# Transformer block with gated sequence mixer, pooling and 32-expert top-4 routing

A Trainium2 kernel in Tile, and a series of changes to it. Each change is traced through the code, then its result is given.

The mixer normalises 512 tokens, runs its projections as float32r high and low parts on the PE, and writes residual rows to `yd` and normalised rows to `h2d`. The `moe` part then walks `g["way"]`: for each expert, `gp` gathers blocks of 32 tokens, the PE multiplies them by streamed weights into the `gub` banks, DVE and Activation apply the gated nonlinearity, and the PE multiplies by the down weights. Blocks 0 and 1 of experts 0 to 30 share a pair bank, `dbps[e % 2]`, which `scatter_all` scales into `yp` and adds into `yd` by an accumulating indirect DMA, while the weight matmuls of blocks 2 and 3 run only when the expert's token count passes 64 and 96. The last expert is finished by the step list `FIN`, which also normalises and stores the output. Semaphores derived from recorded tile accesses order the engines, with explicit help from `tc.issue_after`, `tc.keep_in_program_order` and `tc.declare_no_dep`.

## The inputs

The reference program's inputs, by name, type and shape:

~~~text
x: float32 [1, 512, 1024]
norm1_g: float32 [1, 1024]
w_in: float32 [1, 1024, 2568]
ig_b: float32 [1, 4]
fg_b: float32 [1, 4]
conv_w: float32 [1, 4, 1024]
head_norm_g: float32 [1, 512]
pool_w: float32 [1, 4, 128, 128]
pool_scale: float32 [1, 512]
w_out: float32 [1, 1024, 1024]
norm2_g: float32 [1, 1024]
w_router: float32 [1, 1024, 32]
b_router: float32 [1, 32]
w_gate: float32 [1, 32, 1024, 1024]
b_gate: float32 [1, 32, 1024]
w_up: float32 [1, 32, 1024, 1024]
b_up: float32 [1, 32, 1024]
w_down: float32 [1, 32, 1024, 1024]
b_down: float32 [1, 32, 1024]
normf_g: float32 [1024]
~~~

## The kernel

This version passes the check below. Parts that the changes do not touch are left out, as marked.

~~~python
from contextlib import ExitStack
import concourse.bass as bass
import concourse.tile as tile
from concourse import mybir
from concourse.masks import make_identity
from concourse._compat import with_exitstack
F32 = mybir.dt.float32
FR = mybir.dt.float32r
BF = mybir.dt.bfloat16
F16 = mybir.dt.float16
I32 = mybir.dt.int32
U32 = mybir.dt.uint32
AF = mybir.ActivationFunctionType
OP = mybir.AluOpType
AX = mybir.AxisListType
PSUM = bass.MemoryType.PSUM
DRAM = bass.MemoryType.DRAM
S, D = 512, 1024
NT = S // 128
NK = D // 128
H, DH = 4, 128
NE = 32
WINDOWS = (2, 4, 8, 16)
EPS = 1e-5
LIMIT = 7.0
ALPHA = 1.702
NB = 4
BIG = 4096
RING = 5
NRAW = 2
YS = 5
WARM = (5, 4, 10)
LN = 0
FIN = "D2 D0 D1 D3 s0 f0 s1 f1 s2 f2 s3 f3 E3 E2 a3 q3 a2 n3 m3 p3 E0 q2 n2 m2 p2 a0 E1 q0 n0 m0 p0 a1 q1 n1 m1 p1"
RD = 2
ENDM = ("PE", "DVE", "Activation", "Pool")
HA = (False, False)
DBG = {}
CA = 2
PB = 2
MAN = ()
ME = (0,)
@with_exitstack
def tile_block(ctx, tc, x, norm1_g, w_in, ig_b, fg_b, conv_w, head_norm_g, pool_w, pool_scale,
               w_out, norm2_g, w_router, b_router, w_gate, b_gate, w_up, b_up, w_down, b_down,
               normf_g, out):
    nc = tc.nc
    pe, act, dve, gp, sp = nc.tensor, nc.scalar, nc.vector, nc.gpsimd, nc.sync
    def dump(name, ap):
        if name in DBG:
            sp.dma_start(DBG[name], ap)
    const = ctx.enter_context(tc.tile_pool(name="const", bufs=1))
    dram = ctx.enter_context(tc.tile_pool(name="dram", bufs=1, space=DRAM))
    h2d = dram.tile([S * 4, 256], F32, name="h2d")
    yd = dram.tile([S * 4, 256], F32, name="yd")
    md = dram.tile([H, S], F32, name="md")
    ident = const.tile([128, 128], F32, name="ident")
    iota_e = const.tile([128, NE], F32, name="iota_e")
    iota_eb = const.tile([128, 128], F16, name="iota_eb")
    tok4 = const.tile([128, NT], F32, name="tok4")
    qbig = const.tile([128, 1], F32, name="qbig")
    def iotas(pool):
        for dst, pattern, base, mult in ((iota_e, [[1, NE]], 0, 0), (iota_eb, [[16, 32], [1, 4]], 0, 0),
                                         (tok4, [[512, NT]], -BIG, 4)):
            i = pool.tile([128, 128], I32, name="iota_i", tag="iota_i", bufs=4)[:, :dst.shape[1]]
            gp.iota(i, pattern=pattern, base=base, channel_multiplier=mult)
            gp.tensor_copy(dst, i)
        i2 = pool.tile([128, 128], I32, name="iota_j", tag="iota_j", bufs=1)[:, :1]
# ... lines 69 to 71 left out
    gates_k = const.tile([128, NT, 4], F32, name="gates_k")
    v8 = const.tile([128, NT, 8], F32, name="v8")
    ebk = const.tile([128, NT, 4], F32, name="ebk")
    sfk = const.tile([128, NT, 4], I32, name="sfk")
    gi = const.tile([128, NE * NB], I32, name="gi")
    gs = const.tile([128, NE * NB], F32, name="gs")
    cnt = const.tile([1, NE + 1], I32, name="cnt")
    nhalf = const.tile([128, 4], F32, name="nhalf")
    gp.memset(nhalf, -0.5)
    nsq = const.tile([128, 4], F32, name="nsq")
    def rstd_of(pool, src, junk, to=None):
        ssq = pool.tile([128, 1], F32, name="ssq", tag="ssq", bufs=2) if to is None else to[:, 0:1]
        act.activation(junk, src, AF.Square, accum_out=ssq)
        r = pool.tile([128, 1], F32, name="rs", tag="rs", bufs=2) if to is None else to[:, 1:2]
        gp.tensor_scalar(r, ssq, 1.0 / D, EPS, op0=OP.mult, op1=OP.add)
        gp.tensor_tensor(r, r, nhalf[:, 0:1], op=OP.pow)
        return r
    wsrc = [w[0].rearrange("e (p c) f -> e p c f", c=8) for w in (w_gate, w_up, w_down)]
    chunks = []
# ... lines 91 to 97 left out
    def load_chunks(n, held=(False, False), rest=None):
        for _ in range(n):
            i = state[0]
            if i >= len(chunks):
                return
            state[0] += 1
            kind, e, j = key = chunks[i]
            pool, tag = slots[i % len(slots)]
            w = W[key] = pool.tile([128, 4, D], F32, name=tag, tag=tag, bufs=1)
            def load(half, w=w, kind=kind, e=e, j=j):
                if held[half]:
                    tc.keep_in_program_order(gp.memset(w[:, 2 * half, 0:1], 0.0))
                c = 2 * j if kind == "gu" else 4 * j + 2 * half
                sp.dma_start(w[:, 2 * half:2 * half + 2], wsrc[half if kind == "gu" else 2][e, :, c:c + 2, :])
            if kind == "d" and rest is None and i < len(chunks) - 1 and not any(held):
                sp.dma_start(w, wsrc[2][e, :, 4 * j:4 * j + 4, :])
                continue
            load(0)
            if rest is not None or i == len(chunks) - 1:
                (final if rest is None else rest).append(load)
            else:
                load(1)
    def ring_tile():
        assert state[0] >= len(chunks)
        pool, tag = slots[state[0] % len(slots)]
        state[0] += 1
        return pool.tile([128, 4, D], F32, name=tag, tag=tag, bufs=1)
    def open_pool(name, side):
        return ctx.enter_context(tc.tile_pool(name=name, bufs=1, side=side))
    def open_ring(n, side=None):
        pool = open_pool("ring", side)
        slots.extend((pool, f"wr{i}") for i in range(n))
# ... lines 130 to 135 left out
def mixer(tc, nc, ctx, g):
    pe, act, dve, gp, sp = nc.tensor, nc.scalar, nc.vector, nc.gpsimd, nc.sync
    const, wp, ident, rstd_of, x, md = (g[k] for k in ("const", "wp", "ident", "rstd_of", "x", "md"))
    w_in, w_out, load_chunks, open_pool = (g[k] for k in ("w_in", "w_out", "load_chunks", "open_pool"))
    cx = ExitStack()
    pp = cx.enter_context(tc.tile_pool(name="mxp", bufs=1, space=PSUM))
    mc = cx.enter_context(tc.tile_pool(name="mc", bufs=1))
    ones_bf = mc.tile([128, 128], BF, name="ones_bf")
# ... lines 144 to 146 left out
    upper = mc.tile([128, 128], BF, name="upper")
    gp.affine_select(upper, ones_bf, pattern=[[1, 128]], compare_op=OP.is_gt, fill=0.0, base=0,
                     channel_multiplier=-1)
    masks = mc.tile([128, NT, NE], BF, name="masks")
    ci = ExitStack()
    mx = ci.enter_context(tc.tile_pool(name="mx", bufs=1))
    ip = ci.enter_context(tc.tile_pool(name="ip", bufs=1))
    cv = ExitStack()
    av = cv.enter_context(tc.tile_pool(name="av", bufs=1))
    def bank(tag, bufs):
        return pp.tile([128, 512], F32, name=tag, tag=tag, bufs=bufs)
    hhi = ip.tile([128, NK, S], FR, name="hhi")
    hlo = ip.tile([128, NK, S], FR, name="hlo")
    wraw = wp.tile([128, NRAW, D], F32, name="wraw", tag="wraw")
    whi = wp.tile([128, 4, D], FR, name="whi", tag="whi")
    wlo = wp.tile([128, 4, D], FR, name="wlo", tag="wlo")
    hm = wp.tile([128, NT, 512], F32, name="hm", tag="hm")
    turn = {"raw": 0, "split": 0}
    def piece(src, to=None):
        i = turn["raw"] = (turn["raw"] + (to is None)) % NRAW
        rv = (wraw[:, i] if to is None else to).rearrange("p (k n) -> p k n", k=src.shape[1])
        sp.dma_start(rv, src)
        return rv
    def split(rv, low=dve):
        i = turn["split"] = (turn["split"] + 1) % 4
        h3 = whi[:, i].rearrange("p (k n) -> p k n", k=rv.shape[1])
        l3 = wlo[:, i].rearrange("p (k n) -> p k n", k=rv.shape[1])
        act.activation(h3, rv, AF.Copy)
        low.tensor_tensor(l3, rv, h3.bitcast(F32), op=OP.subtract)
        return h3, l3
    def rows_piece(col, i, to=None):
        return piece(w_in[0, i * 256:(i + 1) * 256, col:col + 512].rearrange("(k p) n -> p k n", p=128), to)
    def cols_piece(col):
        return piece(w_in[0, :, col:col + 128].rearrange("(k p) n -> p k n", p=128))
    vs = av.tile([128, NT, H, 130], F32, name="vs")
    n1 = tc.tile_pool(name="n1", bufs=1)
    np_ = n1.__enter__()
    xt = [np_.tile([128, D], F32, name=f"x{t}") for t in range(NT)]
    ldx = lambda t: sp.dma_start(xt[t], x[0, t * 128:(t + 1) * 128, :])
    g1r = np_.tile([1, D], F32, name="g1r")
    sp.dma_start(g1r, g["norm1_g"])
    ones = np_.tile([1, 128], F32, name="ones")
# ... lines 189 to 197 left out
    wg_raw = np_.tile([128, NK, 8], F32, name="wg_raw")
    sp.dma_start(wg_raw, w_in[0, :, 2048:2056].rearrange("(k p) n -> p k n", p=128))
    igb = mx.tile([H, 2], F32, name="igb")
    sp.dma_start(igb[:, 0:1], g["ig_b"].rearrange("l h -> h l"))
    sp.dma_start(igb[:, 1:2], g["fg_b"].rearrange("l h -> h l"))
    prow = np_.tile([128, 128], F32, name="prow")
# ... lines 204 to 209 left out
    wg = np_.tile([128, NK, 100], FR, name="wg")
    gp.memset(wg.bitcast(F32), 0.0)
    cT = mx.tile([128, NT, 36], F32, name="cT")
    pcols = mc.tile([128, 48], F32, name="pcols")
    g["iotas"](np_)
    def moving(ws, t, ps, ks=range(NK)):
        sl = slice(t * 128, (t + 1) * 128)
        for k in ks:
            hi, lo = ws[k // 2]
            pe.matmul(ps, hhi[:, k, sl], hi[:, k % 2, :], start=(k == 0), stop=False)
            pe.matmul(ps, hhi[:, k, sl], lo[:, k % 2, :], start=False, stop=False)
            pe.matmul(ps, hlo[:, k, sl], hi[:, k % 2, :], start=False, stop=(k == NK - 1))
    def stationary(w, ps):
        hi, lo = w
        for k in range(NK):
            pe.matmul(ps, hi[:, k, :], hhi[:, k, :], start=(k == 0), stop=False)
            pe.matmul(ps, hi[:, k, :], hlo[:, k, :], start=False, stop=False)
            pe.matmul(ps, lo[:, k, :], hhi[:, k, :], start=False, stop=(k == NK - 1))
    def scale(t):
        junk = np_.tile([128, D], F32, name="junk", tag="junk", bufs=1)
        r = rstd_of(np_, xt[t], junk)
        for half in range(2):
            cs = slice(half * 512, (half + 1) * 512)
            dve.scalar_tensor_tensor(xt[t][:, cs], xt[t][:, cs], r, g1b[half], op0=OP.mult, op1=OP.mult)
# ... lines 234 to 242 left out
    def evac(t, tr):
        for half in range(2):
            ks, sl = slice(half * 4, half * 4 + 4), slice(t * 128, (t + 1) * 128)
            act.activation(hhi[:, ks, sl], tr[half], AF.Copy)
            dve.tensor_tensor(hlo[:, ks, sl], tr[half], hhi[:, ks, sl].bitcast(F32), op=OP.subtract)
    def store_v(t, ps):
        act.activation(vs[:, t, :, 0:128], ps.rearrange("p (h d) -> p h d", h=H), AF.Copy)
# ... lines 250 to 294 left out
    at = at_ctx.enter_context(tc.tile_pool(name="at", bufs=1))
    ig, z, y, u = (hm[0:H, j, :] for j in range(4))
    r, m = (at.tile([128, S], F32, name=n, tag="mb", bufs=2)[0:H] for n in "rm")
    cm = at.tile([36, S], F32, name="cm")
# ... lines 299 to 321 left out
    def columns():
        ps = bank("ms", 2)
        for t in range(NT):
            pe.transpose(ps[:, t * 36:(t + 1) * 36], cm[:, t * 128:(t + 1) * 128], ident[:36, :36])
        dve.tensor_copy(cT.rearrange("p t c -> p (t c)"), ps[:, :NT * 36])
    offs = [0, 512, 896, 1152]
    def warm(n, ps):
        for _ in range(n):
            pe.matmul(ps, ones_bf, ones_bf[:, None, :].to_broadcast([128, 4, 128]), start=True, stop=True)
    def conv(half, h):
# ... lines 332 to 335 left out
        a = at.tile([128, S], F32, name="ca", tag="ca", bufs=CA)
# ... lines 337 to 339 left out
        sg = at.tile([128, S], F32, name=f"qk{half}", tag=f"qk{half}", bufs=2)
# ... lines 341 to 346 left out
    def decay(h):
        mb = at.tile([128, S], F32, name="mb", tag="mb", bufs=2)
        act.dma_start(mb, md[h].partition_broadcast(128))
        P = at.tile([128, 1280], F32, name="P", tag="P", bufs=PB)
# ... lines 351 to 365 left out
    def values(h, P):
        st = at.tile([128, NT, 6], F32, name="st", tag="st", bufs=2)
        mv = at.tile([128, NT, 2], F32, name="mv", tag="mv", bufs=2)
        den = at.tile([128, NT], F32, name="den", tag="den", bufs=2)
# ... lines 370 to 383 left out
        r = at.tile([128, NT], F32, name="rr", tag="rr", bufs=2)
        sc = at.tile([128, NT], F32, name="sc", tag="sc", bufs=2)
        nb = at.tile([128, NT], F32, name="nb", tag="nb", bufs=2)
# ... lines 387 to 400 left out
    def ogate(t):
        if t == 0:
            ops["w"] = [split(rows_piece(1536, i)) for i in range(4)]
        ops[t] = bank("acc", 3) if t < 3 else bank("sc", 1)
        moving(ops["w"], t, ops[t])
# ... lines 406 to 432 left out
    ym = yp.tile([128, 8, S], F32, name="ym", tag="ym")
    po_ctx = ExitStack()
    po = po_ctx.enter_context(tc.tile_pool(name="po", bufs=1))
    plw = po.tile([128, 4, 128], F32, name="plw")
    act.dma_start(plw, g["pool_w"][0].rearrange("g c d -> c g d"))
    rc = po.tile([128, 16], F32, name="rc")
    rci = po.tile([128, 16], I32, name="rci")
# ... lines 440 to 442 left out
    def gate_sigmoid(t):
        og = ym[:, 4 + t, :]
        act.activation(og, ops[t], AF.Sigmoid)
        dve.tensor_tensor(hm[:, t, :], og, hm[:, t, :], op=OP.mult)
    def gate_out(t):
        sl = slice(t * 128, (t + 1) * 128)
        ps = bank("tr", 2)
        for h in range(H):
            pe.transpose(ps[:, h * 128:(h + 1) * 128], hm[:, t, h * 128:(h + 1) * 128], ident)
        act.activation(ym[:, 0:4, sl], ps.rearrange("p (h s) -> p h s", h=H), AF.Copy)
    def pool_in(i):
# ... lines 454 to 457 left out
        up = po.tile([128, 16 + S], F32, name="up", tag="up", bufs=1)
# ... lines 459 to 461 left out
        while sh < wn:
            nx = po.tile([128, 16 + S], F32, name="pw", tag="pw", bufs=2)
# ... lines 464 to 469 left out
        e = po.tile([128, 16], F32, name="pe_", tag="pe_", bufs=2)
# ... lines 471 to 473 left out
    def pool_out(i, pl):
        ps = bank("ms", 2)
        pe.matmul(ps, plw[:, i, :], pl, start=True, stop=True)
        act.activation(ym[:, 4 + i, :], ps, AF.Copy)
# ... lines 478 to 492 left out
    rp = cx.enter_context(tc.tile_pool(name="op", bufs=1, side="right"))
    xr = {}
    def residual(t):
        xr[t] = rp.tile([128, D], F32, name="xr", tag="xr", bufs=2)
        sp.dma_start(xr[t], x[0, t * 128:(t + 1) * 128, :])
    g2b = rp.tile([128, D], F32, name="g2b")
    brb = rp.tile([128, NE], F32, name="brb")
    wr = rp.tile([128, NK, NE], F32, name="wr")
    def early():
        sp.dma_start(g2b, g["norm2_g"][0].partition_broadcast(128))
        sp.dma_start(wr, g["w_router"][0].rearrange("(k p) e -> p k e", p=128))
        sp.dma_start(brb, g["b_router"][0].partition_broadcast(128))
        gp.tensor_tensor(wr, wr, pcols[:, 36:44, None].to_broadcast([128, NK, NE]), op=OP.mult)
# ... lines 506 to 508 left out
    R = {t: {} for t in range(NT)}
    small = lambda t: bank("ms", 2) if t < 2 else bank("acc", 3)
    def add(t, nh):
        o, x1 = R[t], xr[t]
        if nh == 0:
            o["ms"] = rp.tile([128, 2], F32, name="ms", tag="msq", bufs=2)
        cs = slice(nh * 512, (nh + 1) * 512)
        dve.tensor_tensor(x1[:, cs], x1[:, cs], o["acc"][nh], op=OP.add)
        act.activation(o["acc"][nh], x1[:, cs], AF.Square, scale=D ** -0.5, accum_out=o["ms"][:, nh:nh + 1])
    def turn_(t, nh):
        o, x1 = R[t], xr[t]
        hT = o["hT", nh] = (rp.tile([128, 4, 128], F32, name="hT", tag="hT", bufs=1) if t < 3 else
# ... lines 521 to 527 left out
    def rstd(t):
        o = R[t]
        r = o["r"] = rp.tile([128, 1], F32, name="r", tag="r", bufs=2)
        gp.tensor_scalar(r, o["ms"][:, 0:1], o["ms"][:, 1:2], EPS, op0=OP.add, op1=OP.add)
        gp.tensor_tensor(r, r, g["nhalf"][:, 0:1], op=OP.pow)
    def weigh(t, js, whole=False):
        ic = lambda z, j: z[:, j * 256:(j + 1) * 256].rearrange("p (i c) -> p i c", c=8)
        if 0 in js:
            R[t]["h2"] = rp.tile([128, 4, 8, 32], F32, name="h2", tag="h2", bufs=2)
# ... lines 537 to 542 left out
    def norm(t):
        h2 = R[t]["h2"].rearrange("p j c i -> p (j c i)")
        act.activation(h2, h2, AF.Copy, scale=R[t]["r"])
    def store_x(t):
        act.dma_start(rows(g["yd"], t), xr[t])
    def store_h(t):
        act.dma_start(rows(g["h2d"], t), R[t]["h2"].rearrange("p j c i -> p (j c i)"))
    def logits(t, ks):
        o = R[t]
        if 0 in ks:
            o["lg"] = small(t)[:, :NE]
        for k in ks:
            pe.matmul(o["lg"], o["hT", k // 4][:, k % 4, :], wr[:, k, :], start=(k == 0), stop=(k == NK - 1))
    def best(t, fill=None):
        o, fill = R[t], fill or (lambda: None)
        lg = rp.tile([128, NE], F32, name="lg", tag="lg", bufs=2)
# ... lines 559 to 563 left out
        i8 = rp.tile([128, 8], U32, name="i8", tag="i8", bufs=2)
# ... lines 565 to 567 left out
        o["oh"] = rp.tile([128, 4, NE], F32, name="oh", tag="oh", bufs=2)
# ... lines 569 to 571 left out
    def count(t):
        o = R[t]
        o["rank"] = small(t)[:, :NE]
        pe.matmul(o["rank"], upper, masks[:, t, :], start=True, stop=(t == 0))
        for tb in range(t):
            pe.matmul(o["rank"], ones_bf, masks[:, tb, :], start=False, stop=(tb == t - 1))
    def place(t):
        o = R[t]
        dve.tensor_tensor(o["oh"], o["oh"], o["rank"][:, None, :].to_broadcast([128, 4, NE]), op=OP.mult)
        rk, bi = (rp.tile([128, 4], I32, name=n, tag=n, bufs=2) for n in ("rk", "bi"))
# ... lines 582 to 586 left out
        o["s"] = rp.tile([128, 4, 32], F16, name="ohs", tag="ohs", bufs=2)
        o["e"] = rp.tile([128, 4, 128], F16, name="rh", tag="rh", bufs=1)
        dve.tensor_tensor(o["s"], iota_e[:, None, :].to_broadcast([128, 4, 32]),
                          sfk[:, t, :, None].to_broadcast([128, 4, 32]), op=OP.is_equal)
    def mark(t, k):
        dve.tensor_scalar(R[t]["e"][:, k, :], iota_eb, ebk[:, t, k:k + 1], tok4[:, t:t + 1],
                          op0=OP.is_equal, op1=OP.mult)
    def enlist(t):
        o = R[t]
        for k in range(4):
            for q in range(4):
                pe.matmul(lists[q * 32:(q + 1) * 32, :128], o["s"][:, k, :], o["e"][:, k, :],
                          start=(t == 0 and k == 0), stop=(t == NT - 1 and k == 3))
    def wpiece(k):
        return split(piece(w_out[0, k * 128:(k + 1) * 128, :].rearrange("(k p) n -> p k n", k=1)))
    yst = wp.tile([128, 4, 2, 256], FR, name="yst", tag="hm")
    yst = [yst[:, i] for i in range(4)] + [rp.tile([128, 2, 256], FR, name=f"ys{i}") for i in range(YS - 4)]
    turn["y"] = 0
    def ysplit(k, t0):
        i = turn["y"] = (turn["y"] + 1) % YS
        hi, lo = yst[i][:, 0], yst[i][:, 1]
        y = ym[:, k, t0 * 128:t0 * 128 + 256]
        col = pcols[:, 44 + k:45 + k] if k < 4 else pcols[:, 28 + k:29 + k]
        act.activation(hi, y, AF.Copy, scale=col)
        dve.scalar_tensor_tensor(lo, y, col, hi.bitcast(F32), op0=OP.mult, op1=OP.subtract)
        return hi, lo
    def project(w, y, k, t, ps, halves=(0, 1)):
        hi, lo = (z[:, 0, :] for z in w)
        yhi, ylo = (z[:, t % 2 * 128:t % 2 * 128 + 128] for z in y)
        for nh in halves:
            cs = slice(nh * 512, (nh + 1) * 512)
            pe.matmul(ps[nh], yhi, hi[:, cs], start=(k == first), stop=False)
            pe.matmul(ps[nh], yhi, lo[:, cs], start=False, stop=False)
            pe.matmul(ps[nh], ylo, hi[:, cs], start=False, stop=(k == last))
    ws, ys = {}, {}
    orders = {0: (0, 1, 2, 3, 7, 6, 5, 4), 2: (7, 6, 5, 4, 0, 1, 2, 3)}
# ... lines 623 to 641 left out
        def proj(t, nh):
            for k in held:
                project(ws[k], ys[k], k, t, ps[t], (nh,))
# ... lines 645 to 667 left out
    xgt = g["xgt"] = wp.tile([128, 8, 256], F32, name="xgt", tag="wraw")
# ... lines 669 to 720 left out
    par_ = wp.tile([128, 2048], FR, name="par", tag="hm")
    par = g["par"] = par_[:, 0:1536].rearrange("p (k n) -> p k n", k=2)
    g["spare"] = par_[:, 1536:2048].rearrange("p (k n) -> p k n", k=4)
    braw = xgt[:, 4:7].rearrange("p i n -> p (i n)")
    act.activation(par[:, 0], braw, AF.Copy)
    gp.tensor_tensor(par[:, 1], braw, par[:, 0].bitcast(F32), op=OP.subtract)
    dve.tensor_scalar(gi, lists[:, :128], qbig, None, op0=OP.add)
# ... lines 728 to 730 left out
def moe(tc, nc, ctx, g):
    pe, act, dve, gp, sp = nc.tensor, nc.scalar, nc.vector, nc.gpsimd, nc.sync
    const, ident = (g[k] for k in ("const", "ident"))
    gi, gs, cnt, h2d, yd, sfk, ebk, gates_k, v8, iota_e, iota_eb = (
# ... lines 735 to 739 left out
    with tc.tile_pool(name="mo", bufs=1) as mo, tc.tile_pool(name="mop", bufs=1, space=PSUM) as pp:
        gub = [pp.tile([128, 512], F32, name=f"gub{b}") for b in range(NB)]
        dbp, dbq = (pp.tile([128, 512], F32, name=n) for n in ("dbp", "dbq"))
        db = [dbp[:, 0:256], dbq[:, 256:512], gub[2][:, 0:256], gub[3][:, 0:256]]
        gb = pp.tile([128, 512], F32, name="gb")
        yb = pp.tile([128, 512], F32, name="yb")
        dbps = [dbp, yb]
        gbs = mo.tile([128, 512], F32, name="gbs")
        selh, selq = g["spare"][:, 0:2], g["spare"][:, 2:4]
        yp = mo.tile([128, 512], F32, name="yp")
        gip = mo.tile([128, NE], I32, name="gip")
        gsp = mo.tile([128, NE], F32, name="gsp")
        ydp = yd.rearrange("(r k) w -> r (k w)", k=2)
        XT, AT, GR = {}, {}, {}
        scat = []
        def gather_block(e, b):
            return gp.indirect_dma_start(out=xg[b], out_offset=None, in_=h2d,
                                         in_offset=bass.IndirectOffsetOnAxis(
                                             ap=gi[:, e * NB + b:e * NB + b + 1], axis=0),
                                         bounds_check=S * 4 - 1, oob_is_err=False)
        def gather(e, between=None):
            gather_block(e, 0)
            i = gather_block(e, 1)
            if between:
                between()
            with tc.issue_after(i.ins):
                GR[e] = gp.value_load(cnt[0:1, e:e + 1], min_val=0, max_val=S)
            with tc.If(GR[e] > 64):
                gather_block(e, 2)
                with tc.If(GR[e] > 96):
                    gather_block(e, 3)
            if e == 0:
                g["rest"][0](1)
        def select(e, k):
            act.activation(selq[:, k].rearrange("p (q i) -> p q i", q=4),
                           ident[:, 4 * e:4 * e + 4, None].to_broadcast([128, 4, 32]), AF.Copy)
        def xpose(e):
            XT[e] = []
            for b in range(NB):
                t = mo.tile([128, 256], F32, name=f"xt{b}", tag=f"xt{b}", bufs=2) if b < 3 else xgt[:, 4]
                i = dve.transpose(t, xg[b])
                if b:
                    tc.keep_in_program_order(i)
                XT[e].append(t)
        def each(e, mm):
            if e == NE - 1:
                for b in (2, 0, 1, 3):
                    some(e, mm, b, range(8))
                return
            with tc.If(CR[e] > 64):
                mm(e, (2,), range(8))
                with tc.If(CR[e] > 96):
                    mm(e, (3,), range(8))
            mm(e, (0, 1), range(8))
        def some(e, mm, b, cs):
            with tc.If(CR[e] > 32 * b) if b > 1 else ExitStack():
                mm(e, (b,), cs)
        def bias(k, ps, c0, c1, alone=True):
            with tc.issue_after(last[0]) if last and alone else ExitStack():
                for part in range(2):
                    i = pe.matmul(ps, selq[:, k], par[:, part, c0:c1], start=(part == 0), stop=(part == 1 and alone))
            if not last:
                last[:] = [i.ins]
        def gu_mm(e, blocks, cs):
            for c in cs:
                w = W["gu", e, c // 2].rearrange("p (g c) f -> p g c f", g=2)
                for b in blocks:
                    for q in range(4):
                        i = pe.matmul(gub[b][q * 32:(q + 1) * 32, :], XT[e][b][:, c * 32:(c + 1) * 32],
                                  w[:, :, c % 2, q * 256:(q + 1) * 256], start=(c == 0), stop=(c == 7))
                    if b == 1:
                        last[:] = [i.ins]
        def act_blocks(e):
            ts, sgs = {}, {}
            def bound(b):
                t = ts[b] = mo.tile([128, 512], F32, name="t", tag="t", bufs=4)
                dve.tensor_tensor(t, gub[b], gbs, op=OP.add)
                dve.tensor_scalar(t[:, 0:256], t[:, 0:256], LIMIT, None, op0=OP.min)
                sg = sgs[b] = mo.tile([128, 256], F32, name="sg", tag="sy", bufs=5)
                act.activation(sg, t[:, 0:256], AF.Sigmoid, scale=ALPHA)
                dve.tensor_scalar(t[:, 256:], t[:, 256:], LIMIT, -LIMIT, op0=OP.min, op1=OP.max)
            def product(b):
                swiglu(dve, ts[b], sgs[b])
                AT[e, b] = (mo.tile([128, 256], F32, name=f"at{b}", tag=f"at{b}", bufs=2) if b < 3
                            else xgt[:, 6 + e % 2])
                dve.transpose(AT[e, b].rearrange("p (c s) -> p c s", c=8), sgs[b].rearrange("p (i c) -> p c i", c=8))
            if e < NE - 1:
                for b in (2, 3, 0, 1):
                    bound(b)
                for b in (2, 3, 0, 1):
                    product(b)
            else:
                bound(2)
                bound(0)
                product(2)
                bound(1)
                product(0)
                bound(3)
                product(1)
                product(3)
        def quarter(e, b):
            return db[b] if e == NE - 1 else dbq[:, (b - 2) * 256:(b - 1) * 256]
        def halves(e):
            for k in range(2):
                act.activation(selh[:, k].rearrange("p (h i) -> p h i", h=2),
                               ident[:, 4 * e + k:4 * e + k + 3:2, None].to_broadcast([128, 2, 64]), AF.Copy)
        def pair_mm(e, cs):
            dbp = dbps[e % 2]
            if 0 in cs:
                for k in range(2):
                    for part in range(2):
                        pe.matmul(dbp[:, k * 256:(k + 1) * 256], selh[:, k], par[:, part, 512:768],
                                  start=(k == 0 and part == 0), stop=False)
            for c in cs:
                w = W["d", e, c // 4]
                for h in range(2):
                    for b in range(2):
                        r = (2 * h + b) * 32
                        i = pe.matmul(dbp[r:r + 32, :], AT[e, b][:, c * 32:(c + 1) * 32],
                                      w[:, c % 4, h * 512:(h + 1) * 512], start=False, stop=(c == 7))
            last[:] = [i.ins]
        def d_mm(e, blocks, cs):
            if e < NE - 1 and blocks == (0, 1):
                return pair_mm(e, cs)
            if 0 in cs:
                for b in blocks:
                    bias(1, quarter(e, b), 512, 768, False)
            for c in cs:
                w = W["d", e, c // 4]
                for b in blocks:
# ... lines 870 to 873 left out
                    if b == 1:
                        last[:] = [i.ins]
        def y_block(e, b):
            y = xgt[:, 5] if b == 3 else mo.tile([128, 256], F32, name="y", tag="sy", bufs=5)
            act.activation(y, quarter(e, b), AF.Copy, scale=gs[:, e * NB + b:e * NB + b + 1])
            return y
        def pairs():
            for q in range(4):
                sl, b = slice(q * 32, (q + 1) * 32), q % 2
                dve.tensor_scalar(gip[sl], gi[sl, b::NB], 1, None, op0=OP.arith_shift_right)
                dve.tensor_copy(gsp[sl], gs[sl, b::NB])
        def softmax():
            nv = mo.tile([128, NT], F32, name="nv")
            sm = mo.tile([128, NT], F32, name="sm")
            dve.tensor_scalar(nv, v8[:, :, 0], -1.0, None, op0=OP.mult)
            for t in range(NT):
                act.activation(gates_k[:, t, :], v8[:, t, 0:4], AF.Exp, bias=nv[:, t:t + 1], accum_out=sm[:, t:t + 1])
            dve.reciprocal(sm, sm)
            dve.tensor_tensor(gates_k, gates_k, sm[:, :, None].to_broadcast([128, NT, 4]), op=OP.mult)
            ps = yb[:, :128]
            for t in range(NT):
                o = mo.tile([128, 4, 32], F32, name="o32", tag="t", bufs=4)
                r = mo.tile([128, 4, 128], F32, name="r32", tag="t", bufs=4)
                dve.tensor_tensor(o, iota_e[:, None, :].to_broadcast([128, 4, 32]),
                                  sfk[:, t, :, None].to_broadcast([128, 4, 32]), op=OP.is_equal)
                for k in range(4):
                    dve.tensor_scalar(r[:, k, :], iota_eb, ebk[:, t, k:k + 1], gates_k[:, t, k:k + 1],
                                      op0=OP.is_equal, op1=OP.mult)
                    for q in range(4):
                        pe.matmul(ps[q * 32:(q + 1) * 32, :], o[:, k, :], r[:, k, :], start=(t == 0 and k == 0),
                                  stop=(t == NT - 1 and k == 3))
            dve.tensor_copy(gs, ps)
            pairs()
        def scatter(e, b, to, rows, index, y):
            i = gp.indirect_dma_start(out=to, out_offset=bass.IndirectOffsetOnAxis(ap=index, axis=0), in_=y,
                                      in_offset=None, bounds_check=rows - 1, oob_is_err=False, compute_op=OP.add)
            for other, o in scat:
                if other == e:
                    tc.declare_no_dep(i.ins, o.ins, reason="an expert's tokens differ")
            scat.append((e, i))
            return i
        def scatter_block(e, b, y):
            scatter(e, b, yd, S * 4, gi[:, e * NB + b:e * NB + b + 1], y)
        def scatter_all(e):
            act.activation(yp, dbps[e % 2], AF.Copy, scale=gsp[:, e:e + 1])
            ys = {b: y_block(e, b) for b in (2, 3)}
            i = scatter(e, 0, ydp, S * 2, gip[:, e:e + 1], yp)
            with tc.issue_after(i.ins), tc.If(GR[e] > 64):
                scatter_block(e, 2, ys[2])
                with tc.If(GR[e] > 96):
                    scatter_block(e, 3, ys[3])
        def for_blocks(e, f):
            f(0)
            f(1)
            with tc.If(GR[e] > 64):
                f(2)
                with tc.If(GR[e] > 96):
                    f(3)
        def finish_early():
            a, t2 = g["ring_tile"](), g["ring_tile"]()
            t2 = t2.rearrange("p a b -> p (a b)")
            nfb, nfq, yg, junk = t2[:, 0:1024], t2[:, 1024:1280], t2[:, 1280:2304], t2[:, 2304:3328]
            nf = g["normf_g"]
            sp.dma_start(nfb, nf.partition_broadcast(128))
            for q in range(4):
                sp.dma_start(nfq[q * 32:(q + 1) * 32, :], nf[q * 256:(q + 1) * 256].partition_broadcast(32))
            gp.memset(yg, 0.0)
            quarters, qi = t2[:, 3328:3456], t2[:, 3456:3584].bitcast(I32)
            gp.iota(qi, pattern=[[1, 128]], base=128, channel_multiplier=-1)
# ... lines 943 to 945 left out
            def fetch(b):
                gp.indirect_dma_start(out=yg[:, b * 256:(b + 1) * 256], out_offset=None, in_=yd,
                                      in_offset=bass.IndirectOffsetOnAxis(ap=gi[:, e * NB + b:e * NB + b + 1], axis=0),
                                      bounds_check=S * 4 - 1, oob_is_err=False)
# ... lines 950 to 954 left out
            if RD == NT:
                g["final"][0](1)
            return dict(a=a, nfb=nfb, yg=yg, nfq=nfq, junk=junk, quarters=quarters, sums=t2[:, 3584:3600])
        def read(a, t):
            sp.dma_start(a[:, t], yd[t * 512:(t + 1) * 512, :].rearrange("(p j) w -> p (j w)", j=4))
        def scale(a, junk, sums, t):
            RS[t] = rstd_of(None, a[:, t], junk, sums[:, 2 * t:2 * t + 2])
        def result(a, nfb, t):
            dve.scalar_tensor_tensor(a[:, t], a[:, t], RS[t], nfb, op0=OP.mult, op1=OP.mult)
        RS = {}
        g["read"] = read
        g["scale"], g["result"] = scale, result
        def finish(a, nfb, yg, nfq, junk, quarters, sums):
            e = NE - 1
            orows = out[0].rearrange("t (q n) -> (t q) n", q=4)
            def put(b):
                i = gp.indirect_dma_start(out=orows, out_offset=bass.IndirectOffsetOnAxis(
                    ap=gi[:, e * NB + b:e * NB + b + 1], axis=0), in_=zs[b], in_offset=None,
                    bounds_check=S * 4 - 1, oob_is_err=False)
                for o in puts:
                    tc.declare_no_dep(i.ins, o.ins, reason="an expert's tokens differ")
                puts.append(i)
            def store(t):
                result(a, nfb, t)
                sp.dma_start(out[0, t * 128:(t + 1) * 128, :], a[:, t])
            zs, puts = [yg[:, b * 256:(b + 1) * 256] for b in range(NB)], []
            def add(b):
                dve.scalar_tensor_tensor(zs[b], db[b], gs[:, e * NB + b:e * NB + b + 1], zs[b], op0=OP.mult, op1=OP.add)
                act.activation(junk[:, :256], zs[b], AF.Square, accum_out=sums[:, 2 * b:2 * b + 1])
            def sumq(b):
                pe.matmul(yb[:, b:b + 1], quarters, sums[:, 2 * b:2 * b + 1], start=True, stop=True)
            def norm(b):
                r = sums[:, 2 * b + 1:2 * b + 2]
                dve.tensor_scalar(r, yb[:, b:b + 1], 1.0 / D, EPS, op0=OP.mult, op1=OP.add)
                gp.tensor_tensor(r, r, nhalf[:, 0:1], op=OP.pow)
            def mul(b):
                r = sums[:, 2 * b + 1:2 * b + 2]
                dve.scalar_tensor_tensor(zs[b], zs[b], r, nfq, op0=OP.mult, op1=OP.mult)
            def final_put(b):
                with tc.If(GR[e] > 32 * b) if b > 1 else ExitStack():
                    put(b)
            todo = dict(s=lambda t: scale(a, junk, sums[:, 8:], t), f=store, a=add, q=sumq, n=norm, m=mul, p=final_put,
                        d=lambda b: some(e, d_mm, b, range(8)), D=lambda b: some(e, d_mm, b, range(4)),
                        E=lambda b: some(e, d_mm, b, range(4, 8)))
            for step in FIN.split():
                todo[step[0]](int(step[1]))
        CR, last = {}, []
        if MAN:
            ctx.enter_context(tc.manual_schedule(engines={getattr(mybir.EngineType, n) for n in MAN}))
        def begin():
            for ps in gub[2:] + [dbq]:
                dve.memset(ps, 0.0)
        select(0, 0)
        gather(0, begin)
        load_chunks(1, held=(True, True))
        bias(0, gb, 0, 512)
        act.activation(gbs, gb, AF.Copy)
        xpose(0)
        g["order"].close()
        final = {}
        for kind, e in g["way"]:
            if kind == "gu":
                with tc.issue_after(last[0]):
                    CR[e] = pe.value_load(cnt[0:1, e:e + 1], min_val=0, max_val=S)
                if e + 1 < NE:
                    gather(e + 1)
                    xpose(e + 1)
                with tc.manual_schedule(engines={mybir.EngineType.PE}) if e in ME else ExitStack():
                    if e:
                        bias(0, gb, 0, 512)
                        act.activation(gbs, gb, AF.Copy)
                    if e + 1 < NE:
                        select(e + 1, 0)
                    each(e, gu_mm)
                load_chunks(4)
                if e == 0:
                    softmax()
                if e == NE - 1:
                    select(e, 1)
                act_blocks(e)
                continue
            if e < NE - 1:
                select(e, 1)
                halves(e)
                each(e, d_mm)
            load_chunks(2)
            if e < NE - 1:
                scatter_all(e)
# ... lines 1043 to 1048 left out
        most = g["most"] = nc.values_load(cnt[0:1, NE:NE + 1], min_val=0, max_val=S)
        with tc.If(most > 32 * NB):
            for b in range(NB):
                scatter_block(NE - 1, b, y_block(NE - 1, b))
def overflow(tc, nc, ctx, g):
    pe, act, dve, gp, sp = nc.tensor, nc.scalar, nc.vector, nc.gpsimd, nc.sync
    cnt, h2d, yd, sfk, ebk, iota_e, tok4, qbig, gates_k = (
        g[k] for k in ("cnt", "h2d", "yd", "sfk", "ebk", "iota_e", "tok4", "qbig", "gates_k"))
    wg, wu, wd = (g[k][0].rearrange("e (p c) f -> p e c f", c=8) for k in ("w_gate", "w_up", "w_down"))
    with tc.If(g["most"] > 32 * NB):
        with tc.tile_pool(name="ov", bufs=1) as ov, tc.tile_pool(name="ovp", bufs=1, space=PSUM) as pp:
            nblk = ov.tile([1, NE], I32, name="nblk")
            dve.tensor_scalar(nblk, cnt[:, :NE], 31.0, None, op0=OP.add)
            dve.tensor_scalar(nblk, nblk, 5, None, op0=OP.arith_shift_right)
            ids_i = ov.tile([128, 2, D], F32, name="w", tag="w", bufs=2)[:, 0, :NE * 16].bitcast(I32)
            ids = ov.tile([128, NE * 16], F32, name="ids")
            gp.iota(ids_i, pattern=[[1, NE * 16]], base=0, channel_multiplier=0)
            gp.tensor_copy(ids, ids_i)
            sff = ov.tile([128, NT, 4], F32, name="sff")
            gp.tensor_copy(sff, sfk)
            vals = ov.tile([128, NT * 4, 2], F32, name="vals")
# ... lines 1070 to 1072 left out
            with tc.For_i(0, NE, 1) as e:
                n_e = nc.values_load(nblk[0:1, bass.ds(e, 1)], min_val=0, max_val=16)
                with tc.For_i(NB, n_e, 1) as b:
                    eq = ov.tile([128, NT * 4], F32, name="eq")
                    dve.tensor_scalar(eq, ebk.rearrange("p t k -> p (t k)"), ids[:, bass.ds(e * 16 + b, 1)], None,
                                      op0=OP.is_equal)
                    rh = ov.tile([128, NT * 4, 2], F32, name="rh")
                    dve.tensor_tensor(rh, vals, eq[:, :, None].to_broadcast([128, NT * 4, 2]), op=OP.mult)
                    pl = pp.tile([128, 2], F32, name="pl")
                    for i in range(NT * 4):
                        oh = ov.tile([128, 32], F32, name="oh", tag="oh", bufs=2)
# ... lines 1084 to 1086 left out
                    gx = ov.tile([128, 1], I32, name="gx")
                    gc = ov.tile([128, 1], F32, name="gc")
                    dve.tensor_scalar(gx, pl[:, 0:1], qbig, None, op0=OP.add)
                    dve.tensor_copy(gc, pl[:, 1:2])
                    xg = ov.tile([128, 256], F32, name="xg")
# ... lines 1092 to 1095 left out
                    xt = ov.tile([128, 256], F32, name="xt")
                    dve.transpose(xt, xg)
                    bias = ov.tile([128, 3, 256], F32, name="bias")
# ... lines 1099 to 1102 left out
                    ps = pp.tile([128, 512], F32, name="ps")
                    for c in range(8):
                        w = ov.tile([128, 2, D], F32, name="w", tag="w", bufs=2)
                        for j, src in enumerate((wg, wu)):
                            sp.dma_start(w[:, j, :], src[:, bass.ds(e, 1), c, :].rearrange("p e f -> p (e f)"))
                        for q in range(4):
                            pe.matmul(ps[q * 32:(q + 1) * 32, :], xt[:, c * 32:(c + 1) * 32],
                                      w[:, :, q * 256:(q + 1) * 256], start=(c == 0), stop=(c == 7))
                    t = ov.tile([128, 512], F32, name="t")
                    sg = ov.tile([128, 256], F32, name="sg")
                    at = ov.tile([128, 256], F32, name="at")
                    dve.tensor_tensor(t, ps, bias[:, 0:2, :].rearrange("p j n -> p (j n)"), op=OP.add)
                    dve.tensor_scalar(t[:, 0:256], t[:, 0:256], LIMIT, None, op0=OP.min)
                    dve.tensor_scalar(t[:, 256:], t[:, 256:], LIMIT, -LIMIT, op0=OP.min, op1=OP.max)
                    act.activation(sg, t[:, 0:256], AF.Sigmoid, scale=ALPHA)
                    swiglu(dve, t, sg)
                    dve.transpose(at.rearrange("p (c s) -> p c s", c=8), sg.rearrange("p (i c) -> p c i", c=8))
                    p2 = pp.tile([128, 256], F32, name="p2")
                    for c in range(8):
                        w = ov.tile([128, 2, D], F32, name="w", tag="w", bufs=2)
                        sp.dma_start(w[:, 0, :], wd[:, bass.ds(e, 1), c, :].rearrange("p e f -> p (e f)"))
                        for q in range(4):
                            pe.matmul(p2[q * 32:(q + 1) * 32, :], at[:, c * 32:(c + 1) * 32],
                                      w[:, 0, q * 256:(q + 1) * 256], start=(c == 0), stop=(c == 7))
                    y = ov.tile([128, 256], F32, name="y")
                    dve.tensor_tensor(y, p2, bias[:, 2, :], op=OP.add)
                    dve.tensor_scalar(y, y, gc, None, op0=OP.mult)
                    gp.indirect_dma_start(out=yd, out_offset=bass.IndirectOffsetOnAxis(ap=gx, axis=0), in_=y,
                                          in_offset=None, bounds_check=S * 4 - 1, oob_is_err=False, compute_op=OP.add)
        with tc.tile_pool(name="cb", bufs=1) as cb:
            nfb = cb.tile([128, D], F32, name="nfb")
            act.dma_start(nfb, g["normf_g"].partition_broadcast(128))
            a = cb.tile([128, NT, D], F32, name="a")
            junk = cb.tile([128, D], F32, name="junk")
            sums = cb.tile([128, 2 * NT], F32, name="sums")
            for t in range(NT):
                g["read"](a, t)
            for t in range(NT):
                g["scale"](a, junk, sums, t)
                g["result"](a, nfb, t)
                sp.dma_start(g["out"][0, t * 128:(t + 1) * 128, :], a[:, t])
def swiglu(dve, t, sg):
    dve.tensor_tensor(sg, sg, t[:, 0:256], op=OP.mult)
    dve.scalar_tensor_tensor(sg, t[:, 256:], 1.0, sg, op0=OP.add, op1=OP.mult)
_INS = ["x", "norm1_g", "w_in", "ig_b", "fg_b", "conv_w", "head_norm_g", "pool_w", "pool_scale", "w_out",
        "norm2_g", "w_router", "b_router", "w_gate", "b_gate", "w_up", "b_up", "w_down", "b_down", "normf_g"]
_OUTS = [((1, 512, 1024), "float32")]
def kernel(**inputs):
# ... lines 1151 to 1157 left out
    for name in _INS:
        a = _np.ascontiguousarray(inputs[name])
        arrays[f"in_{name}_dram"] = a
        args.append(nc.dram_tensor(f"in_{name}_dram", a.shape, _mybir.dt.from_np(a.dtype), kind="ExternalInput").ap())
    for i, (shape, dtype) in enumerate(_OUTS):
        dt = _mybir.dt.from_np(_np.dtype(dtype))
        args.append(nc.dram_tensor(f"out_{i}_dram", shape, dt, kind="ExternalOutput").ap())
# ... lines 1165 to 1170 left out
~~~

## The check

Each version is built for the chip and then run in the instruction-level simulator with its race detector on. The run must end, and the outputs must be finite and agree with the reference within bounds. A version can fail by a data race (a PSUM bank conflict among them), a semaphore race, a deadlock, NaN or inf, wrong values, a read of memory that it has not written, or a refusal by the build. The simulator fills memory that was never written with NaN and refuses most reads of bytes that still belong to an earlier tile. Tile gives a tile its slot at its first write; tiles of one tag take their slots in the order in which the code first writes them, while other ready work may be reordered; a deadlock over slots is found when the kernel is built.

## Change 1, to the kernel above

~~~diff
--- before.py
+++ after.py
@@ -31,10 +31,12 @@
 YS = 5
 WARM = (5, 4, 10)
 LN = 0
-FIN = "D2 D0 D1 D3 s0 f0 s1 f1 s2 f2 s3 f3 E3 E2 a3 q3 a2 n3 m3 p3 E0 q2 n2 m2 p2 a0 E1 q0 n0 m0 p0 a1 q1 n1 m1 p1"
+FIN = "D2 D0 D1 E2 s0 f0 s1 f1 s2 E0 a2 q2 f2 s3 f3 n2 m2 E1 a0 q0 a1 n0 m0 q1 p2 n1 p0 m1 p1 d3 a3 q3 n3 m3 p3"
 RD = 2
 ENDM = ("PE", "DVE", "Activation", "Pool")
 HA = (False, False)
+GU_STEPS = {0: 2, 1: 2, 30: 4, 31: 4, NE: 1}
+D_STEPS = {NE: 1}
 DBG = {}
 CA = 2
 PB = 2
@@ -742,8 +744,7 @@
         dbp, dbq = (pp.tile([128, 512], F32, name=n) for n in ("dbp", "dbq"))
         db = [dbp[:, 0:256], dbq[:, 256:512], gub[2][:, 0:256], gub[3][:, 0:256]]
         gb = pp.tile([128, 512], F32, name="gb")
-        yb = pp.tile([128, 512], F32, name="yb")
-        dbps = [dbp, yb]
+        yb = pp.tile([128, 512], F32, name="yb")[:, :256]
         gbs = mo.tile([128, 512], F32, name="gbs")
         selh, selq = g["spare"][:, 0:2], g["spare"][:, 2:4]
         yp = mo.tile([128, 512], F32, name="yp")
@@ -781,16 +782,18 @@
                 if b:
                     tc.keep_in_program_order(i)
                 XT[e].append(t)
-        def each(e, mm):
-            if e == NE - 1:
-                for b in (2, 0, 1, 3):
-                    some(e, mm, b, range(8))
-                return
-            with tc.If(CR[e] > 64):
-                mm(e, (2,), range(8))
-                with tc.If(CR[e] > 96):
-                    mm(e, (3,), range(8))
-            mm(e, (0, 1), range(8))
+        def each(e, mm, steps):
+            for i in range(steps):
+                cs = range(8 * i // steps, 8 * (i + 1) // steps)
+                if e == NE - 1 and i == steps - 1:
+                    for b in (2, 0, 1, 3):
+                        some(e, mm, b, cs)
+                    continue
+                mm(e, (0, 1), cs)
+                with tc.If(CR[e] > 64):
+                    mm(e, (2,), cs)
+                    with tc.If(CR[e] > 96):
+                        mm(e, (3,), cs)
         def some(e, mm, b, cs):
             with tc.If(CR[e] > 32 * b) if b > 1 else ExitStack():
                 mm(e, (b,), cs)
@@ -844,7 +847,6 @@
                 act.activation(selh[:, k].rearrange("p (h i) -> p h i", h=2),
                                ident[:, 4 * e + k:4 * e + k + 3:2, None].to_broadcast([128, 2, 64]), AF.Copy)
         def pair_mm(e, cs):
-            dbp = dbps[e % 2]
             if 0 in cs:
                 for k in range(2):
                     for part in range(2):
@@ -915,7 +917,7 @@
         def scatter_block(e, b, y):
             scatter(e, b, yd, S * 4, gi[:, e * NB + b:e * NB + b + 1], y)
         def scatter_all(e):
-            act.activation(yp, dbps[e % 2], AF.Copy, scale=gsp[:, e:e + 1])
+            act.activation(yp, dbp, AF.Copy, scale=gsp[:, e:e + 1])
             ys = {b: y_block(e, b) for b in (2, 3)}
             i = scatter(e, 0, ydp, S * 2, gip[:, e:e + 1], yp)
             with tc.issue_after(i.ins), tc.If(GR[e] > 64):
@@ -934,9 +936,9 @@
             t2 = t2.rearrange("p a b -> p (a b)")
             nfb, nfq, yg, junk = t2[:, 0:1024], t2[:, 1024:1280], t2[:, 1280:2304], t2[:, 2304:3328]
             nf = g["normf_g"]
-            sp.dma_start(nfb, nf.partition_broadcast(128))
+            act.dma_start(nfb, nf.partition_broadcast(128))
             for q in range(4):
-                sp.dma_start(nfq[q * 32:(q + 1) * 32, :], nf[q * 256:(q + 1) * 256].partition_broadcast(32))
+                act.dma_start(nfq[q * 32:(q + 1) * 32, :], nf[q * 256:(q + 1) * 256].partition_broadcast(32))
             gp.memset(yg, 0.0)
             quarters, qi = t2[:, 3328:3456], t2[:, 3456:3584].bitcast(I32)
             gp.iota(qi, pattern=[[1, 128]], base=128, channel_multiplier=-1)
@@ -1025,18 +1027,16 @@
                         act.activation(gbs, gb, AF.Copy)
                     if e + 1 < NE:
                         select(e + 1, 0)
-                    each(e, gu_mm)
+                    each(e, gu_mm, GU_STEPS.get(e, GU_STEPS[NE]))
                 load_chunks(4)
                 if e == 0:
                     softmax()
-                if e == NE - 1:
-                    select(e, 1)
                 act_blocks(e)
                 continue
+            select(e, 1)
             if e < NE - 1:
-                select(e, 1)
                 halves(e)
-                each(e, d_mm)
+                each(e, d_mm, D_STEPS.get(e, D_STEPS[NE]))
             load_chunks(2)
             if e < NE - 1:
                 scatter_all(e)
~~~

The change splits each expert's matmuls into configurable steps in `each`, uses `dbp` alone for pair sums, reorders `FIN`, and moves `select(e, 1)` and the `nfb` and `nfq` loads. Two things are to be checked: whether each `gub[b]` receives all eight `c` contributions once, opening only at `c == 0`, and whether `dbp` is copied into `yp` before the next expert's `pair_mm` starts in it.

`each` takes `range(8 * i // steps, 8 * (i + 1) // steps)`. With 1, 2 or 4 steps the ranges are 0..7, two fours or four pairs, so every c occurs in exactly one. For expert 31 the first three steps test `CR[e]` against 64 and 96; the last calls `some`, where `32 * b` is again 64 and 96. `gu_mm` sets `start=(c == 0)`, and each `gub[b]` is a 2 KiB bank of its own, so interleaved blocks clear no bits of each other. Each block opens once and sums eight chunks.

`D_STEPS` gives 1, so `pair_mm` covers c 0..7 in one call. `scatter_all` follows in the same pass of the loop, and `act.activation(yp, dbp, AF.Copy, scale=gsp[:, e:e + 1])` reads `dbp`. The next expert's starting matmul belongs to a later pass and is a write after that recorded read, so the PE waits for Activation. One bank is enough.

`FIN` keeps the order too: D2, E2, a2; D0, E0, a0; D1, E1, a1; and `d3` spans all eight chunks before a3.

Verdict: it passes the check.

Result: the version passed the check.

## Change 2, on top of change 1

~~~diff
--- before.py
+++ after.py
@@ -919,8 +919,8 @@
         def scatter_all(e):
             act.activation(yp, dbp, AF.Copy, scale=gsp[:, e:e + 1])
             ys = {b: y_block(e, b) for b in (2, 3)}
-            i = scatter(e, 0, ydp, S * 2, gip[:, e:e + 1], yp)
-            with tc.issue_after(i.ins), tc.If(GR[e] > 64):
+            scatter(e, 0, ydp, S * 2, gip[:, e:e + 1], yp)
+            with tc.If(GR[e] > 64):
                 scatter_block(e, 2, ys[2])
                 with tc.If(GR[e] > 96):
                     scatter_block(e, 3, ys[3])
~~~

The change removes `tc.issue_after(i.ins)` from `scatter_all`, so the `tc.If(GR[e] > 64)` block is no longer queued explicitly behind the pair scatter. Two things are to be checked: whether the scatters of blocks 2 and 3 still follow earlier experts' accumulations into the same rows of `yd`, and whether the `If` block can take any place the scheduler allows on `gp` without a cycle of waits.

Each scatter has `compute_op=OP.add`, so it reads and rewrites rows of `yd`; `ydp` is the same bytes as 1024 rows of 512. Expert e traces its pair scatter first and block 2 next. The pair scatter gets its wait from expert e-1's accesses. Block 2's nearest recorded access is that pair scatter, and `tc.declare_no_dep(i.ins, o.ins, ...)` strikes that edge because `other == e`. Block 2 was thus held behind expert e-1 only by standing on `gp` after the pair scatter's wait.

Now the pair scatter must wait until expert e-1's DMA has landed, while the `If` block needs only `GR[e]`, `gi`, `ys[2]` and `ys[3]`. It can go first, and then reads `yd` with no wait on expert e-1's pair scatter. The Trainium skill's page "DMA: Bandwidth & Descriptors" says one queue does not order two DMAs and that overlapping accumulates lose additions, so a chip is harmed too. The mean load is 512 × 4 / 32 = 64, so fuller experts enter the block.

At the second place, `ys` comes from Activation reading finished PE sums, so no circle of waits forms.

Verdict: it fails with a data race.

Result: the version failed with a data race.

~~~text
RaceCondition: Single-core race (core 0)
READ(yd_61) without proper synchronization with prior op WRITE(yd_61) that updates DMASW6_49 to 160, but this READ only waited on DMASW6_49 >= 144. Both are SDMA packets (numbered per (queue, engine) ring, over the whole run, in the order their producers registered them): prior is packet #43 on SWDGE queue 0 (qPoolDynamic) engine 3; current is packet #47 on SWDGE queue 0 (qPoolDynamic) engine 0: different SDMA engines of one queue, and nothing but a waited semaphore orders packets across engines. Remedy: wait the earlier DMA's semaphore before issuing the later one, or keep every packet of one [cut]
[cut]
~~~

## Change 3, to the kernel above

~~~diff
--- before.py
+++ after.py
@@ -844,7 +844,6 @@
                 act.activation(selh[:, k].rearrange("p (h i) -> p h i", h=2),
                                ident[:, 4 * e + k:4 * e + k + 3:2, None].to_broadcast([128, 2, 64]), AF.Copy)
         def pair_mm(e, cs):
-            dbp = dbps[e % 2]
             if 0 in cs:
                 for k in range(2):
                     for part in range(2):
~~~

The change removes the local `dbp = dbps[e % 2]` from `pair_mm`, so its matmuls write the enclosing `dbp` for every expert. Two things are to be checked: whether each expert's sums in `dbp` are read before the next expert's `pair_mm` starts a group there, and whether `dbps[e % 2]`, which `scatter_all` copies into `yp`, is the bank that `pair_mm` filled for that expert.

`pair_mm` now uses the enclosing `dbp` for every expert. `scatter_all` keeps `act.activation(yp, dbps[e % 2], AF.Copy, scale=gsp[:, e:e + 1])` with `dbps = [dbp, yb]`. For an even expert the copy reads `dbp`, and the next start there waits for that read. For an odd expert nothing reads `dbp`, and the next `pair_mm` overwrites its sums.

The odd expert's copy reads `yb`, all 512 columns. Once `pair_mm` has left that bank, its one writer before then is `softmax`, through `ps = yb[:, :128]`; `sumq` writes it only in `finish`. Columns 128 to 511, 384 of them, have never been written in this tile. The pool `mop` holds four `gub` banks, `dbp`, `dbq`, `gb` and `yb`, which is all eight PSUM banks, so those columns still carry the bytes of the mixer's PSUM tiles, and the read is refused.

A second fault lies behind it: the odd experts' results would be wrong even if the read were allowed, on a chip as well. The refusal comes first, at the first odd copy, before any output exists.

Verdict: it reads memory that it has not written, or goes out of bounds.

Result: the version read memory that it had not written, or went out of bounds.

~~~text
RuntimeError: Attempt to read data for psum tensor yb_2003 (id: 96) accessed memory that's potentially conflicting with
  - sc_1659 (line 157, id: 78)
~~~
